# A change to a kernel

A Trainium2 kernel in raw Bass. Each change is traced through the code before it is run; then its result is given, and at the end why.

## The inputs

From the reference program:

~~~python
D_MODEL = 1024
BATCH = 1
SEQ = 512
DEPTH = 2
GRID_W = 64
CTX_LEN = 256
FOUR_GROUPS = 4
FOUR_GC = D_MODEL // 8
FOUR_WIDTH = FOUR_GROUPS * FOUR_GC
NA_HEADS = 8
NA_HEAD_DIM = D_MODEL // 16
NA_WIDTH = NA_HEADS * NA_HEAD_DIM
NA_WIN_ROWS = 8
NA_WIN_COLS = 16
POOL_SIZES = (2, 4, 8, 16)
POOL_GC = D_MODEL // len(POOL_SIZES)
MLP_HIDDEN = 4 * D_MODEL
N_MOD = 6
RMS_EPS = 1e-6
N_EVEN = (DEPTH + 1) // 2
N_ODD = DEPTH // 2
DEPTH_2 = 1
ATTN_HEAD_DIM = 64
ATTN_Q_HEADS = 16
ATTN_KV_HEADS = 2
ATTN_GROUP = ATTN_Q_HEADS // ATTN_KV_HEADS
ATTN_WIDTH = ATTN_Q_HEADS * ATTN_HEAD_DIM
ATTN_KV_WIDTH = ATTN_KV_HEADS * ATTN_HEAD_DIM
WINDOW = 128
ATTN_BLOCK = 128
HGRN_EXPAND = 128
HGRN_HEADS = D_MODEL // HGRN_EXPAND
HGRN_K = HGRN_EXPAND
HGRN_V = D_MODEL // HGRN_HEADS
HGRN_KEY_WIDTH = HGRN_HEADS * HGRN_K
HGRN_WIDTH = HGRN_HEADS * HGRN_V
CHUNK = 64
FFN_HIDDEN = -(-(8 * D_MODEL) // (3 * 256)) * 256
EPS = 1e-6
NEG_INF = -1e30
IN_WIDTH = sum(IN_SPLITS)
def setup_inputs(seed=0):
    out = dict(first_inputs(seed))
    for name, value in second_inputs(seed + 1).items():
        if name != "x":
            out[name + "_2"] = value
    return out
def setup_inputs(seed=0):
    import zlib
    import numpy as np
    out = dict(_drawn_inputs(seed))
    spreads = {}
    factors = {'norm1_g': 5.946,
     'q_norm_g': 8.0,
     'k_norm_g': 8.0,
     'rpb': 8.0,
     'norm_mix_g_2': 4.952,
     'b_in_2': 8.0,
     'attn_sinks_2': 58.927,
     'hgrn_lb_logits_2': 8.0,
     'hgrn_norm_g_2': 8.0,
     'norm_ffn_g_2': 3.247}
    for name, (base, spread) in spreads.items():
        noise = np.random.default_rng([zlib.crc32(name.encode()), seed]).standard_normal(out[name].shape)
        drawn = base * np.exp(spread * noise) if base else spread * noise
        out[name] = __import__('jax').numpy.asarray(drawn.astype(out[name].dtype))
    for name, factor in factors.items():
        out[name] = (out[name] * factor).astype(out[name].dtype)
    return out
~~~

## The kernel

This version passes the check below. Parts that the changes do not touch are left out, as marked.

~~~python
from contextlib import ExitStack
import numpy as np
import concourse.bass as bass
from concourse import mybir
F32 = mybir.dt.float32
F32R = mybir.dt.float32r
ALU = mybir.AluOpType
ACT = mybir.ActivationFunctionType
AX_X = mybir.AxisListType.X
P = 128
D = 1024
KC = D // P
S = 512
L = 256
BC = 256
# ... lines 16 to 21 left out
QT, QC = 4, 16
# ... lines 23 to 29 left out
FIRST, _at = {}, 0
for _name, _n in PLAN:
    FIRST[_name] = _at
    _at += _n
BLOCKS = _at
NORM = {"x": 0, "ctx": 1, "mlp0": 2, "pool": 3, "mlp1": 4, "mix2": 5, "ffn": 6, "final": 7}
# ... lines 36 to 42 left out
C_ID, C_ONH, C_ONE, C_EPS, C_EPSQ, C_ONV, C_SEL, C_END = 0, 128, 256, 257, 258, 259, 387, 389
V_G1, V_G2, V_QG, V_KG, V_MIX, V_FFN, V_FIN, V_PS, V_HG, V_BQ, V_BK, V_BGA, V_BGB, V_BHQ, V_BHF, V_BHG, V_LB, V_SINK, V_END = (
    0, 16, 32, 33, 34, 42, 50, 58, 66, 74, 82, 83, 91, 99, 107, 115, 123, 139, 155)
HG_HEADS = 8
def build_program(nc, t):
    es = ExitStack()
    with es:
# ... lines 50 to 62 left out
        wh = at("wh", [P, 2, KC, BC], F32R, o); o += 16 * KB
        wl = at("wl", [P, 2, KC, BC], F32R, o); o += 16 * KB
# ... lines 65 to 67 left out
        vec = at("vec", [P, V_END + 5], F32, o); o += 640
# ... lines 69 to 101 left out
        sq = at("sq", [P, 2, S], F32, A + 80 * KB)
# ... lines 103 to 106 left out
        sqs1 = at("sqs1", [P, S], F32, A + 72 * KB)
        mask = at("mask", [P, 3, 256], F32, A + 24 * KB)
        acc = at("acc", [P, 2, 2 * BC], F32, A + 88 * KB)
        rrow = at("rrow", [P, 2, P], F32, A + 74 * KB)
        ah = at("ah", [P, KC, S], F32R, A)
        al = at("al", [P, KC, S], F32R, A + 16 * KB)
# ... lines 113 to 156 left out
        fin = at("fin", [P, KC, S], F32, A + 40 * KB)
        bank = [nc.alloc_psum_tensor(f"bank{i}", [P, S], F32) for i in range(8)]
        raw_full = [sem(f"raw_full{i}") for i in range(RAW)]
        split_hi, split_lo = sem("split_hi"), sem("split_lo")
        bank_full = [sem(f"bank_full{i}") for i in range(4)]
        bank_free = [sem(f"bank_free{i}") for i in range(4)]
# ... lines 163 to 169 left out
        sq_summed, sq_ready, sq_added, sum_full, root_ready, rstd_ready, rms_full = (
            sem("sq_summed"), sem("sq_ready"), sem("sq_added"), sem("sum_full"), sem("root_ready"), sem("rstd_ready"), sem("rms_full"))
# ... lines 172 to 196 left out
        hg_in, att_zero = sem("hg_in"), sem("att_zero")
        q_sig, f_sig, k_done, f_lin, f_log = sem("q_sig"), sem("f_sig"), sem("k_done"), sem("f_lin"), sem("f_log")
        cum_ready, diff_ready, ex_done, qd_done, kd_done, qb_done, kr_done = (
            sem("cum_ready"), sem("diff_ready"), sem("ex_done"), sem("qd_done"), sem("kd_done"), sem("qb_done"), sem("kr_done"))
        krt_full, krt_copied, att_full, att_done, upd_full, st_done, oh_full = (
            sem("krt_full"), sem("krt_copied"), sem("att_full"), sem("att_done"), sem("upd_full"), sem("st_done"), sem("oh_full"))
        osq_ready, osum_full, oroot_ready, orstd_ready, on_ready, on_gated, yh_ready = (
            sem("osq_ready"), sem("osum_full"), sem("oroot_ready"), sem("orstd_ready"), sem("on_ready"), sem("on_gated"), sem("yh_ready"))
        y_hi, y_lo, m_hi, m_lo = sem("y_hi"), sem("y_lo"), sem("m_hi"), sem("m_lo")
        gs_ready, gz_ready, zv_ready, z_hi, z_lo, out_ready = (
# ... lines 207 to 212 stand in the diff
        def keys2(n):
            return 2 * P if n else P
        ident = con[:, C_ID:C_ID + P]
        ones_h = con[:, C_ONH:C_ONH + P]
        ones_v = con[:, C_ONV:C_ONV + P]
        sel = con[:, C_SEL:C_SEL + 2]
        one_col = con[:, C_ONE:C_ONE + 1]
        eps_col = con[:, C_EPS:C_EPS + 1]
        epsq_col = con[:, C_EPSQ:C_EPSQ + 1]
        def f32(x):
# ... lines 223 to 229 left out
        def bank_of(b, half):
            return 2 * (b % 2) + half
        def used(b, q=0, per=0):
            return b // 2 + (per // 2) * q if per else b // 2
        def count(b, q=0, per=0):
            return b + per * q if per else b
        def lows(b, quarter=4, q=0, per=0):
            return 4 * b + quarter + 4 * per * q if per else 4 * b + quarter
        def chunks_of(b, per=0):
            return 2 if not per and FIRST["pool"] <= b < FIRST["pool"] + 4 else KC
        def wait_block(eng, b, q=0, per=0):
            eng.wait_ge(bank_full[bank_of(b, 1)], used(b, q, per) + 1)
# ... lines 242 to 249 left out
        def hn_wait(eng, i):
# ... lines 251 to 253 left out
            else:
                b = {"k": 2, "q": 4}[kind] + m // 2
                eng.wait_ge(bank_full[bank_of(b, m % 2)], used(b) + 1)
# ... lines 257 to 263 left out
        def added(name):
            return 6 * (NORM[name] - 2 - (NORM[name] > NORM["mlp1"]))
        def norm_sqs(name):
            return sqs0 if name == "ctx" else sqs1
        def norm_banks(name):
            return bank[6], bank[7]
# ... lines 270 to 279 left out
        def plain(name):
            return (mh, ml) if name == "mix2" else (ah, al)
        def plain_gain(name, k):
# ... lines 283 to 285 left out
            return vec[:, c:c + 1]
# ... lines 287 to 313 left out
        def _(sp):
            def load(b, src, q=0, per=0, nk=KC):
                if per or b >= RAW:
                    sp.wait_ge(split_hi, lows(b - RAW, 4, q, per))
                    sp.wait_ge(split_lo, lows(b - RAW, 4, q, per))
                sp.dma_start(raw[:, b % RAW, 0:nk, :], src).then_inc(raw_full[b % RAW], 16)
# ... lines 320 to 329 left out
            sp.dma_start(vec[:, 0:V_END], t["vecs"]).then_inc(const_in, 16)
# ... lines 331 to 384 left out
            for g in range(FG):
                load(b0 + g, t["w_pool"][g], nk=2)
# ... lines 387 to 403 left out
            for dst, src in ((cmask, "cmask"), (bhrow, "bhrow")):
                sp.dma_start(dst[:], t[src]).then_inc(hg_in, 16)
            b0 = FIRST["hgrn"]
            with sp.Fori(0, 4) as q:
                for j in range(4):
                    load(b0 + j, t["w_hg"][4 * q + j], q, 4)
            for j in range(8):
                load(FIRST["gb"] + j, t["w_gb"][j] if j < 4 else t["w_bb"][j - 4])
            for j in range(4):
                load(FIRST["wout2"] + j, t["w_out2"][j])
            b0 = FIRST["ffn"]
            with sp.Fori(0, 2) as q:
                for j in range(12):
                    src = t["w_gu"][8 * q + j] if j < 8 else t["w_dn"][4 * q + j - 8]
# ... lines 418 to 427 stand in the diff
                s = b % RAW
                nk = chunks_of(b, per)
                if part == 1:
                    act.activation(wh[:, b % 2, nk // 2:nk], raw[:, s, nk // 2:nk], ACT.Copy).then_inc(split_hi, 4)
                    return
                act.wait_ge(raw_full[s], 16 * (b // RAW + 1) + 16 * (per // RAW) * q if per else 16 * (b // RAW + 1))
                slot, c = place(b, per)
                if (per or b >= 2) and not c:
                    act.wait_ge(bank_full[bank_of(b, 1)], used(b, q, per))
                if 2 <= b < 4:
                    act.wait_ge(ctx_full, b - 1)
                if part == 0:
                    act.activation(wh[:, b % 2, 0:nk // 2], raw[:, s, 0:nk // 2], ACT.Copy)
                    return
                act.activation(wh[:, slot, c:c + nk], raw[:, s, 0:nk], ACT.Copy).then_inc(split_hi, 4)
            def squares(name, src, ks, n=S):
                i = NORM[name]
                for k in ks:
                    h_wait(act, name, k)
                    if k >= 2:
                        act.wait_ge(sq_added, added(name) + max(k - 2, 1))
                    elif i:
                        act.wait_ge(sum_full, i)
                    act.activation(sq[:, k % 2, 0:n], src[:, k, :], ACT.Square).then_inc(sq_ready, 1)
            def plain_highs(name, ks):
                for k in ks:
# ... lines 454 to 456 left out
                    act.activation(plain(name)[0][:, k, :], h[:, k, :], ACT.Identity, scale=plain_gain(name, k)).then_inc(xhi_ready, 1)
            def statistics(name, ks):
                for k in ks:
                    squares(name, h, (k,))
                    if name in EARLY:
                        plain_highs(name, (k,))
            def root(name, n=S):
                i = NORM[name]
                act.wait_ge(sum_full, i + 1)
                out, c = (rrow[:, 0, :], P) if name not in ("x", "ctx") else (rc[:, 0, 0:n // P], n // P)
                act.activation(out, norm_banks(name)[0][:, 0:c], ACT.Sqrt, bias=eps_col, scale=P / D).then_inc(root_ready, 1)
            def highs(name, shift, hi, n=S, beside=None, between=None):
                i = NORM[name]
                for k in range(KC):
                    if beside is not None and k in (2, 3):
                        split(beside, part=k - 2)
                    if between is not None and k == 6:
# ... lines 474 to 477 left out
                    if shift is None:
                        ins = act.activation(hi[:, k, :], tt[:, k % 2, 0:n], ACT.Copy)
                    else:
                        ins = act.activation(hi[:, k, :], tt[:, k % 2, 0:n], ACT.Identity, bias=shift(k))
# ... lines 482 to 485 left out
            for k in range(KC):
                h_wait(act, "x", k)
                act.activation(sqx[:, k, :], h[:, k, :], ACT.Square).then_inc(sq_ready, 1)
            split(0)
            root("x")
# ... lines 491 to 493 left out
            def squares_ctx(ks):
                for k in ks:
                    h_wait(act, "ctx", k)
                    act.activation(sqc[:, k, :], ctxT[:, k, :], ACT.Square).then_inc(sq_ready, 1)
            rows_out(0)
            for k in range(KC):
                act.wait_ge(t_ready, k + 1)
                act.activation(uh[:, k, :], tt[:, k % 2, :], ACT.Identity, bias=mx[:, k, 0, 0:1]).then_inc(uhi_ready, 1)
# ... lines 502 to 509 left out
            root("ctx", L)
            highs("ctx", lambda k: mx[:, k, 0, 1:2], uch, L)
            def hn_square(i):
# ... lines 513 to 515 left out
                act.activation(sq[:, i % 2], hn_place(i)[0], ACT.Square).then_inc(hsq_ready, 1)
            def hn_root(i):
# ... lines 518 to 520 left out
                if HN[i][0] == "q":
                    act.activation(tt[:, i % 2], bank[6][:], ACT.Sqrt, bias=epsq_col, scale=float(DH)).then_inc(hroot_ready, 1)
                else:
                    act.activation(tt[:, i % 2], bank[6][:], ACT.Sqrt, bias=eps_col).then_inc(hroot_ready, 1)
            for b in range(8):
# ... lines 526 to 533 left out
                for half in range(2):
# ... lines 535 to 541 left out
                    if b < 2:
                        act.wait_ge(bank_full[bi], used(b) + 1)
                        act.activation(vnat[:, 2 * half:2 * half + 2, BC * b:BC * b + BC],
                                       bank[bi][:].rearrange("p (a n) -> p a n", a=2), ACT.Copy).then_inc(bank_free[bi], 1)
                    if b >= 6:
                        act.wait_ge(bank_full[bi], used(b) + 1)
# ... lines 548 to 595 left out
            def mlp(layer, after):
                b0 = FIRST[f"mlp{layer}"]
                def group(q, last=False, first=False):
                    for j in range(8):
                        for half in range(2 if j < 4 else 0):
                            bi, m = bank_of(b0 + j, half), 2 * j + half
                            if first and j == 0:
# ... lines 603 to 605 left out
                                act.activation(r1[:, m % 2], tt[:, half], ACT.Relu, bias=ccol[:, half:half + 1]).then_inc(first_done, 1)
# ... lines 607 to 656 left out
            for j in range(5):
                for half in range(2 if j < 4 else 1):
                    bi = bank_of(b0 + j, half)
                    out, col = (aqT[:, 2 * j + half, :], V_BQ + 2 * j + half) if j < 4 else (akT[:], V_BK)
                    if j == 0:
                        act.wait_ge(bank_free[bi], used(b0) + 1)
                        act.activation(out, tt[:, half], ACT.Identity, bias=vec[:, col:col + 1]).then_inc(first_done, 1)
                        continue
                    act.wait_ge(bank_full[bi], used(b0 + j) + 1)
                    act.activation(out, bank[bi][:], ACT.Identity, bias=vec[:, col:col + 1]).then_inc(bank_free[bi], 1)
# ... lines 667 to 683 left out
            def o2_high(c):
                act.wait_ge(o2_full, 4 * c + 4)
                act.activation(ah[:, c, :], bank[c % 2][:], ACT.Copy).then_inc(o2_hi, 1)
# ... lines 687 to 704 left out
            def gate_b(g):
                b = FIRST["gb"] + g
                for half in range(2):
                    bi, m = bank_of(b, half), 2 * g + half
                    act.wait_ge(bank_full[bi], used(b) + 1)
                    act.activation(GB_GATE[g][:, half], bank[bi][:], ACT.Sigmoid, bias=vec[:, V_BGB + m:V_BGB + m + 1]).then_inc(bank_free[bi], 1)
            def head_exps(n):
                act.wait_ge(diff_ready, 2 * n + 1)
                act.activation(ex[:, 1], ex[:, 0], ACT.Exp, scale=-1.0).then_inc(ex_done, 1)
# ... lines 714 to 720 left out
            def head_gate(n):
                b, half = g_block(n), n % 2
                act.wait_ge(bank_full[bank_of(b, half)], used(b) + 1)
                if n >= 2:
                    act.wait_ge(yh_ready, n - 1)
                act.activation(hg[:, n % 2], bank[bank_of(b, half)][:], ACT.Sigmoid, bias=vec[:, V_BHG + n:V_BHG + n + 1]).then_inc(bank_free[bank_of(b, half)], 1)
            def head_q(n):
                b = qf_block(n)
                act.wait_ge(bank_full[bank_of(b, 0)], used(b) + 1)
                if n:
                    act.wait_ge(bank_free[bank_of(b - 2, 0)], used(b - 2) + 1)
                act.activation(sgm[:], bank[bank_of(b, 0)][:], ACT.Sigmoid, bias=vec[:, V_BHQ + n:V_BHQ + n + 1]).then_inc(q_sig, 1)
# ... lines 733 to 737 left out
            def head_f(n):
                b = qf_block(n)
                bi = bank_of(b, 1)
                act.wait_ge(bank_full[bi], used(b) + 1)
                if n:
                    act.wait_ge(cum_ready, n)
                act.activation(lf[:], bank[bi][:], ACT.Sigmoid, bias=vec[:, V_BHF + n:V_BHF + n + 1]).then_inc(f_sig, 1)
                if n >= 2:
                    act.wait_ge(kr_done, n - 1)
                act.activation(hk[:, n % 2], bank[bi][:], ACT.Sigmoid, bias=lbs[:, 2, n:n + 1], scale=-1.0).then_inc(bank_free[bi], 1)
# ... lines 748 to 750 left out
            def head_square(n):
# ... lines 752 to 754 left out
                act.activation(osq[:], bank[5][:], ACT.Square).then_inc(osq_ready, 1)
            def head_root(n):
# ... lines 757 to 759 left out
                act.activation(ort[:], bank[4][:], ACT.Sqrt, bias=eps_col).then_inc(oroot_ready, 1)
# ... lines 761 to 787 left out
            for k in range(KC):
# ... lines 789 to 791 left out
                act.activation(ah[:, k, :], yh[:, k, :], ACT.Copy).then_inc(y_hi, 1)
# ... lines 793 to 801 left out
            for j in range(4):
                split(FIRST["wout2"] + j + 1)
                if j:
                    statistics("ffn", (2 * j - 2, 2 * j - 1))
            statistics("ffn", (6,))
            split(FIRST["ffn"] + 1)
            statistics("ffn", (7,))
            root("ffn")
            highs("ffn", None, uh)
            b0 = FIRST["ffn"]
            def gate_units(j, n, q=0, per=0, n_per=0):
                for half in range(2):
# ... lines 814 to 816 left out
                    act.wait_ge((bank_free if scaled else bank_full)[bi], used(b, q, per) + 1)
                    act.wait_ge(gz_ready, SQ0 + (n + half - 1 + n_per * q if per else n + half - 1))
                    act.activation(gs[:, half], tt[:, half] if scaled else bank[bi][:], ACT.Sigmoid).then_inc(gs_ready, 1)
            for j in range(24):
                if j % 12 < 8 and j % 2 == 0:
                    gate_units(j, j - 4 * (j // 12))
                if j:
                    split(b0 + j + 2)
            for j in range(10):
                if j < 6 and j % 2 == 0:
                    gate_units(24 + j, 16 + j)
                if j < 8:
                    split(b0 + 24 + j + 2)
# ... lines 830 to 837 stand in the diff
                pool.wait_ge(split_hi, lows(b, 4, q, per))
                nk = chunks_of(b, per)
                slot, c = place(b, per)
                for k in range(0, nk, 2):
                    pool.tensor_tensor(wl[:, slot, c + k:c + k + 2], raw[:, b % RAW, k:k + 2], f32(wh[:, slot, c + k:c + k + 2]), ALU.subtract).then_inc(split_lo, 8 // nk)
            def add_squares(name, ks, n=S):
                i, sqs = NORM[name], norm_sqs(name)
                for k in ks:
                    if k == 0:
                        continue
                    pool.wait_ge(sq_ready, 8 * i + k + 1)
                    if k == 1:
                        if i:
                            pool.wait_ge(sum_full, i)
                        pool.tensor_tensor(sqs[:, 0:n], sq[:, 0, 0:n], sq[:, 1, 0:n], ALU.add).then_inc(sq_added, 1)
                    else:
                        pool.wait_ge(sq_added, added(name) + k - 1)
                        pool.tensor_tensor(sqs[:, 0:n], sqs[:, 0:n], sq[:, k % 2, 0:n], ALU.add).then_inc(sq_added, 1)
            split(0)
            split(1)
            for k in range(1, KC):
                pool.wait_ge(sq_ready, KC + k + 1)
                if k > 1:
                    pool.wait_ge(c_added, k - 1)
                pool.tensor_tensor(sqc[:, k, :], sqc[:, k - 1, :], sqc[:, k, :], ALU.add).then_inc(c_added, 1)
            def fold(g):
# ... lines 864 to 867 left out
                pool.tensor_tensor(ff[:, g, 0, 1:256], up, down, ALU.add)
# ... lines 869 to 882 left out
            for i, (hp, w) in enumerate(PAIRS):
# ... lines 884 to 887 left out
                for e in range(2):
                    if i >= 2:
                        pool.wait_ge(smax, 2 * (i - 2) + e + 1)
                    pool.tensor_tensor(tm[:, i % 2, e, 0:256].rearrange("p (j c) -> p j c", c=WIN),
                                       tab[:, ROWS * (2 * hp + e):ROWS * (2 * hp + e) + ROWS, TOFF[w]:TOFF[w] + WIN],
                                       mask[:, TMASK[w], :].rearrange("p (j c) -> p j c", c=WIN), ALU.add).then_inc(tm_ready, 1)
# ... lines 894 to 917 left out
            for b in range(FIRST["gb"], FIRST["ffn"]):
                split(b + 1)
                if b > FIRST["wout2"]:
                    k = 2 * (b - FIRST["wout2"] - 1)
                    add_squares("ffn", (k, k + 1))
            add_squares("ffn", (6,))
            with pool.Fori(0, 2) as q:
                for j in range(12):
                    split(FIRST["ffn"] + j + 1, q, 12)
# ... lines 927 to 933 left out
        def _(pe):
            def passes(out, ah_, al_, bh, bl, first, last):
                pe.matmul(out, ah_, bh, start=first, stop=False)
                pe.matmul(out, ah_, bl, start=False, stop=False)
                return pe.matmul(out, al_, bh, start=False, stop=last)
            def product(b, xh, xl, q=0, per=0, nk=KC, ready=None, after=None):
                if per:
                    pe.wait_ge(split_lo, lows(b, 4, q, per))
                order = [(k, half) for k in range(nk) for half in range(2)] if ready else [(k, half) for half in range(2) for k in range(nk)]
                for k, half in order:
                    bi = bank_of(b, half)
                    if k == 0 and (per or b >= 2):
                        pe.wait_ge(bank_free[bi], used(b, q, per))
                    if ready and not half:
                        ready(k)
                    if not per and not half and k % 2 == 0:
                        pe.wait_ge(split_lo, lows(b, 4 if k + 2 == nk else k // 2 + 1))
                    w = slice(P * half, P * half + P)
                    last = passes(bank[bi][:], wh[:, b % 2, k, w], wl[:, b % 2, k, w], xh[:, k, :], xl[:, k, :], k == 0, k == nk - 1)
                    if k == nk - 1:
                        last.then_inc(bank_full[bi], 1)
                        if after:
                            after(half)
            def chunk(b, k, xh, xl):
                if k % 2 == 0:
                    pe.wait_ge(split_lo, lows(b, 4 if k + 2 == KC else k // 2 + 1))
                for half in range(2):
# ... lines 961 to 965 left out
                    if k == KC - 1:
                        last.then_inc(bank_full[bi], 1)
            def normed(name):
                return lambda k: pe.wait_ge(ulo_ready, 8 * NORM[name] + k + 1)
            def product_by_token(b, first=0, nk=KC, ready=None):
                c = place(b)[1]
                for half in range(2):
# ... lines 973 to 975 left out
                    for a in range(2):
                        tok = slice(P * (2 * half + a), P * (2 * half + a) + P)
                        for k in range(nk):
                            if half == 0 and a == 0:
                                if ready:
                                    ready(first + k)
                                if k % 2 == 0:
                                    pe.wait_ge(split_lo, lows(b, k // 2 + 1 if nk == KC else 4))
                            last = passes(bank[bi][:, BC * a:BC * a + BC], uh[:, first + k, tok], ul[:, first + k, tok], wh[:, b % 2, c + k, :], wl[:, b % 2, c + k, :], k == 0, k == nk - 1)
                    last.then_inc(bank_full[bi], 1)
            def keep_clock(n):
                for _ in range(n):
                    pe.matmul(bank[5][:, 0:P], ident, ident, start=True, stop=True)
# ... lines 989 to 992 left out
            def row_sum(k):
                pe.wait_ge(sq_ready, 8 * NORM["mlp1"] + k + 1)
# ... lines 995 to 998 left out
            def norm_sum(name, n=S):
# ... lines 1000 to 1003 left out
                else:
                    pe.wait_ge(sq_added, added(name) + 6)
                    rows(sums_, norm_sqs(name), True, False)
                    pe.wait_ge(sq_ready, 8 * i + 8)
                    last = rows(sums_, sq[:, 1], False, True)
                last.then_inc(sum_full, 1)
            def norm_spread(name, n=S):
                i, rms = NORM[name], norm_banks(name)[1]
                pe.wait_ge(rstd_ready, i + 1)
# ... lines 1013 to 1018 left out
            def normalise(name, n=S):
                norm_sum(name, n)
                if name not in ("x", "ctx"):
                    keep_clock(2)
                norm_spread(name, n)
                if name not in ("x", "ctx"):
                    keep_clock(8)
            def first_product(name, b):
                def ready(k):
# ... lines 1028 to 1065 left out
            def chunk_products(b, k):
                pe.wait_ge(split_lo, lows(b, k // 2 + 1))
                pe.wait_ge(ulo_ready, k + 1)
                for half in range(2):
                    bi = bank_of(b, half)
                    for a in range(2):
                        tok = slice(P * (2 * half + a), P * (2 * half + a) + P)
# ... lines 1073 to 1121 left out
            for b in range(2):
                for a in range(2):
                    tok = slice(P * a, P * a + P)
# ... lines 1125 to 1265 left out
            def mlp(layer):
                b0, i = FIRST[f"mlp{layer}"], NORM[f"mlp{layer}"]
                def group(q, first=False):
                    for j in range(8):
# ... lines 1270 to 1273 left out
                        else:
                            product(b0 + j, ah, al, q, 8,
                                    ready=(lambda k: pe.wait_ge(a_lo, SQ0 + 32 * layer + k + 1 + 8 * q)) if j == 4 else None)
# ... lines 1277 to 1312 left out
            def half_and_half(b, first_by_token, q=0, per=0):
                pe.wait_ge(split_lo, lows(b, 4, q, per))
                for half in range(2):
# ... lines 1316 to 1318 left out
                    if half == (0 if first_by_token else 1):
                        for a in range(4):
                            tok = slice(P * a, P * a + P)
# ... lines 1322 to 1326 left out
                    last.then_inc(bank_full[bi], 1)
            half_and_half(b0 + 4, False)
            def scores2(i):
# ... lines 1330 to 1337 left out
                ks = P * max(0, n - 1)
# ... lines 1339 to 1360 left out
            def gate_part(i):
                g = i // 4
                b, half = FIRST["ga"] + g // 2, g % 2
                if i % 4 == 0:
                    pe.wait_ge(split_lo, lows(b))
# ... lines 1366 to 1371 left out
                if i % 4 == 3:
                    last.then_inc(bank_full[bank_of(b, half)], 1)
# ... lines 1374 to 1393 left out
            for j in range(5, 8):
                product(FIRST["ga"] + j, ah, al)
            def attend(n):
# ... lines 1397 to 1402 left out
                for a in range(4):
                    w = slice(P * a, P * a + P)
# ... lines 1405 to 1409 left out
                for a in range(4):
                    last = pe.transpose(bank[4][:, P * a:P * a + P], ex[:, 3, P * a:P * a + P], ident)
                last.then_inc(krt_full, 1)
            def updates(n):
# ... lines 1414 to 1416 left out
                for j in range(8):
                    r = slice(64 * (j % 2), 64 * (j % 2) + 64)
# ... lines 1419 to 1421 left out
            def outputs(n):
# ... lines 1423 to 1425 left out
                for a in range(4):
                    w = slice(P * a, P * a + P)
                    pe.matmul(bank[5][:, w], hv[:, n // 2 % 2, a, P * (n % 2):P * (n % 2) + P], att[:, w], start=True, stop=False)
                    for j in (2 * a, 2 * a + 1):
                        c = slice(64 * j, 64 * j + 64)
                        last = pe.matmul(bank[5][:, c], st[:, j, :], qb[:, c], start=False, stop=(j % 2 == 1))
                last.then_inc(oh_full, 1)
            def out_sum(n):
                pe.wait_ge(osq_ready, n + 1)
                pe.matmul(bank[4][:], ones_v, osq[:], start=True, stop=True).then_inc(osum_full, 1)
            def unit(b, half):
                pe.wait_ge(split_lo, lows(b))
                bi = bank_of(b, half)
                pe.wait_ge(bank_free[bi], used(b))
                if b < FIRST["gb"] and (b - FIRST["hgrn"]) % 4 == 1:
                    for a in range(2):
                        tok = slice(P * (2 * half + a), P * (2 * half + a) + P)
                        for k in range(KC):
                            last = passes(bank[bi][:, BC * a:BC * a + BC], uh[:, k, tok], ul[:, k, tok], wh[:, b % 2, k, :], wl[:, b % 2, k, :], k == 0, k == KC - 1)
                else:
                    w = slice(P * half, P * half + P)
                    for k in range(KC):
                        last = passes(bank[bi][:], wh[:, b % 2, k, w], wl[:, b % 2, k, w], uh[:, k, :], ul[:, k, :], k == 0, k == KC - 1)
                last.then_inc(bank_full[bi], 1)
# ... lines 1450 to 1463 left out
            for j in range(2, 8):
                if j < 4:
                    product(FIRST["gb"] + j, uh, ul)
                else:
                    product(FIRST["gb"] + j, ah, al, ready=(lambda k: pe.wait_ge(y_lo, k + 1)) if j == 4 else None)
            for j in range(4):
                product(FIRST["wout2"] + j, uh, ul, ready=(lambda k: pe.wait_ge(m_lo, k + 1)) if j == 0 else None)
            b0 = FIRST["ffn"]
            first_product("ffn", b0)
            for q in range(2):
                for j in range(1 - q, 12):
                    if j < 8:
                        product(b0 + 12 * q + j, uh, ul, ready=normed("ffn") if not q and j == 1 else None)
                    else:
                        product(b0 + 12 * q + j, ah, al, ready=(lambda k: pe.wait_ge(z_lo, k + 1 + 8 * q)) if j == 8 else None)
            for j in range(10):
# ... lines 1480 to 1487 stand in the diff
                i, c = NORM[name], n // P
                dve.wait_ge(root_ready, i + 1)
                if i:
                    dve.wait_ge(rms_full, i)
                if name not in ("x", "ctx"):
                    dve.reciprocal(rrow[:, 1, :], rrow[:, 0, :]).then_inc(rstd_ready, 1)
                else:
                    dve.reciprocal(rc[:, 1, 0:c], rc[:, 0, 0:c]).then_inc(rstd_ready, 1)
            def columns_ready(u):
                dve.wait_ge(mod0_full, u + 1)
                b = bmod[:, u:u + 9:8].rearrange("p (e a) -> p e a", a=1)
                dve.tensor_tensor(mx[:, u], bank[4 + u % 2][:, 2 * P:2 * P + 4].rearrange("p (e a) -> p e a", a=2), b.to_broadcast([P, 2, 2]), ALU.add).then_inc(mod0_ready, 1)
                dve.wait_ge(mod0_ready, u + 1)
                out = gm[:, 0:2, :].rearrange("p a k -> p (a k)")[:, 2 * u:2 * u + 2]
                dve.scalar_tensor_tensor(out, mx[:, u, 1], 1.0, vec[:, V_G1 + u:V_G1 + u + 1].to_broadcast([P, 2]), ALU.add, ALU.mult).then_inc(gx_ready, 1)
                dve.wait_ge(gx_ready, u + 1)
            def norm(name, src, gain, shift, hi, lo, n=S):
                i, rms = NORM[name], norm_banks(name)[1]
                dve.wait_ge(rms_full, i + 1)
                def scaled(k):
                    if k >= 2:
                        dve.wait_ge(ulo_ready, 8 * i + k - 1)
                    dve.scalar_tensor_tensor(tt[:, k % 2, 0:n], src[:, k, :], gain(k), rms[:, 0:n], ALU.mult, ALU.mult).then_inc(t_ready, 1)
                def low(k):
                    dve.wait_ge(uhi_ready, 8 * i + k + 1)
                    if shift is None:
                        ins = dve.tensor_tensor(lo[:, k, :], tt[:, k % 2, 0:n], f32(hi[:, k, :]), ALU.subtract)
                    else:
                        ins = dve.scalar_tensor_tensor(lo[:, k, :], tt[:, k % 2, 0:n], shift(k), f32(hi[:, k, :]), ALU.add, ALU.subtract)
# ... lines 1517 to 1531 left out
            def plain_lows(name, ks):
                hi, lo = plain(name)
                for k in ks:
                    dve.wait_ge(xhi_ready, 8 * EARLY[name] + k + 1)
                    dve.scalar_tensor_tensor(lo[:, k, :], h[:, k, :], plain_gain(name, k), f32(hi[:, k, :]), ALU.mult, ALU.subtract).then_inc(xlo_ready, 1)
            def first_scale(name, b):
                for half in range(2):
                    bi = bank_of(b, half)
                    dve.wait_ge(bank_full[bi], used(b) + 1)
                    if half == 0:
                        dve.wait_ge(rsb_ready, EARLY[name] + 1)
                        dve.wait_ge(ulo_ready, 8 * NORM[name] + 8)
                    dve.tensor_tensor(tt[:, half], bank[bi][:], rsb[:], ALU.mult).then_inc(bank_free[bi], 1)
            def gain_of(n, scale, g):
                dve.scalar_tensor_tensor(gm[:, n, :], scale, 1.0, g, ALU.add, ALU.mult).then_inc(gain_ready, 1)
                dve.wait_ge(gain_ready, n - 1)
            def mod_sum(m, q=0, per=0):
# ... lines 1549 to 1551 left out
                if m % 2 == 0:
# ... lines 1553 to 1556 left out
                    dve.tensor_scalar(a, part[:, 0], csil[:, 0, 0:1], None, ALU.mult).then_inc(macc, 1)
                for k in range(1 - m % 2, 4):
                    dve.wait_ge(macc, n + k)
                    dve.scalar_tensor_tensor(a, part[:, k], csil[:, k0 + k, 0:1], a, ALU.mult, ALU.add).then_inc(macc, 1)
            def mod_store(p, q=0, per=0):
# ... lines 1562 to 1568 left out
                dve.tensor_tensor(out, mod_bank(p)[:, 0:4], b, ALU.add).then_inc(mcol_used, 1)
# ... lines 1570 to 1574 left out
            for k in range(1, KC):
                dve.wait_ge(sq_ready, k + 1)
                if k > 1:
                    dve.wait_ge(x_added, k - 1)
                dve.tensor_tensor(sqx[:, k, :], sqx[:, k - 1, :], sqx[:, k, :], ALU.add).then_inc(x_added, 1)
# ... lines 1580 to 1584 left out
            def hn_scale(i):
                src, free, out = hn_place(i)
                dve.wait_ge(hroot_ready, i + 1)
                dve.reciprocal(tt[:, i % 2], tt[:, i % 2]).then_inc(hrstd_ready, 1)
                dve.wait_ge(hrstd_ready, i + 1)
                if HN[i][0] != "q":
                    dve.scalar_tensor_tensor(out, src, vec[:, V_KG:V_KG + 1], tt[:, i % 2], ALU.mult, ALU.mult).then_inc(free, 1)
# ... lines 1592 to 1629 left out
            def normalise(i):
                dve.wait_ge(p_exp, 2 * i + 2)
                dve.reciprocal(stat[:, 9 + 10 * (i % 2), :], stat[:, 7 + 10 * (i % 2), :]).then_inc(p_recip, 1)
                dve.wait_ge(p_recip, i + 1)
                for e in range(2):
                    x = sc[:, i % 3, e, :]
                    dve.tensor_scalar(x, x, stat[:, 9 + 10 * (i % 2), e:e + 1], None, ALU.mult).then_inc(p_norm, 1)
            def o_low(hp):
                dve.wait_ge(o_hi, hp + 1)
                for w in range(QT):
                    out = by_column(ul[:, 4 + hp, :], QC * w, QC)
                    src = bank[2 + hp % 2][:, P * w:P * w + P].rearrange("p (r c) -> p r c", c=QC)
# ... lines 1642 to 1651 left out
            def add_to_h(b, m, gate, q=0, per=0):
                bi = bank_of(b, m % 2)
                dve.wait_ge(bank_full[bi], used(b, q, per) + 1)
# ... lines 1655 to 1773 left out
            def gate_out(g):
                b, half = FIRST["ga"] + g // 2, g % 2
                dve.wait_ge(bank_full[bank_of(b, half)], used(b) + 1)
                dve.tensor_scalar(merged[:, g, :], bank[7][:], vec[:, V_BGA + g:V_BGA + g + 1], None, ALU.add).then_inc(bank_free[bank_of(b, half)], 1)
# ... lines 1778 to 1788 left out
            for j in range(4):
                for half in range(2):
                    b, m = FIRST["ga"] + 4 + j, 2 * j + half
                    bi = bank_of(b, half)
                    dve.wait_ge(bank_full[bi], used(b) + 1)
                    dve.wait_ge(ga_open, m + 1)
                    dve.tensor_tensor(merged[:, m, :], bank[bi][:], merged[:, m, :], ALU.mult).then_inc(bank_free[bi], 1)
# ... lines 1796 to 1798 left out
            def second_branch():
                for j in range(4):
                    for half in range(2):
                        b, m = FIRST["gb"] + 4 + j, 2 * j + half
                        bi = bank_of(b, half)
                        dve.wait_ge(bank_full[bi], used(b) + 1)
# ... lines 1805 to 1808 left out
                        dve.tensor_tensor(mt[:, half], bank[bi][:], GB_GATE[j][:, half], ALU.mult).then_inc(bank_free[bi], 1)
                        dve.wait_ge(bank_free[bi], used(b) + 1)
                        dve.tensor_tensor(merged[:, m, :], merged[:, m, :], mt[:, half], ALU.add).then_inc(merged_ready, 1)
# ... lines 1812 to 1814 left out
            def head_out(n):
# ... lines 1816 to 1818 left out
                dve.tensor_tensor(onum[:], onum[:], hg[:, n % 2], ALU.mult).then_inc(on_gated, 1)
                dve.wait_ge(oroot_ready, n + 1)
                dve.reciprocal(ort[:], ort[:]).then_inc(orstd_ready, 1)
                dve.wait_ge(orstd_ready, n + 1)
                dve.wait_ge(on_gated, n + 1)
                dve.tensor_tensor(yh[:, n, :], onum[:], ort[:], ALU.mult).then_inc(yh_ready, 1)
            def head_decay(n):
# ... lines 1826 to 1828 left out
                dve.tensor_tensor(ex[:, 0], hq[:, s], ex[:, 0], ALU.mult).then_inc(qd_done, 1)
                dve.tensor_tensor(ex[:, 1], hk[:, s], ex[:, 1], ALU.mult).then_inc(kd_done, 1)
                dve.wait_ge(ex_done, 4 * n + 4)
                dve.tensor_tensor(ex[:, 3], hk[:, s], ex[:, 3], ALU.mult).then_inc(kr_done, 1)
                if n:
                    dve.wait_ge(oh_full, n)
                dve.tensor_tensor(qb[:], hq[:, s], ex[:, 2], ALU.mult).then_inc(qb_done, 1)
            def head_q(n):
# ... lines 1837 to 1840 left out
                dve.scalar_tensor_tensor(hq[:, n % 2], bank[bank_of(b, 0)][:], vec[:, V_BHQ + n:V_BHQ + n + 1], sgm[:], ALU.add, ALU.mult).then_inc(bank_free[bank_of(b, 0)], 1)
# ... lines 1842 to 1844 left out
            def head_f(n):
                dve.wait_ge(f_sig, n + 1)
                dve.tensor_scalar(lf[:], lf[:], lbs[:, 1, n:n + 1], lbs[:, 0, n:n + 1], ALU.mult, ALU.add).then_inc(f_lin, 1)
            def head_k(n):
                b = qf_block(n)
                dve.wait_ge(bank_free[bank_of(b, 1)], used(b) + 1)
                dve.tensor_scalar(hk[:, n % 2], hk[:, n % 2], lbs[:, 1, n:n + 1], None, ALU.mult).then_inc(k_done, 1)
            def head_scan(n):
# ... lines 1853 to 1855 left out
                dve.tensor_tensor_scan(cum[:], rmask[:], lf[:], 0.0, ALU.mult, ALU.add).then_inc(cum_ready, 1)
# ... lines 1857 to 1861 left out
                dve.tensor_tensor(ex[:, 0].rearrange("p (j t) -> p j t", t=64), c, c[:, :, 31:32].to_broadcast([P, 8, 64]), ALU.subtract).then_inc(diff_ready, 1)
                dve.tensor_tensor(ex[:, 3].rearrange("p (j t) -> p j t", t=64), c[:, :, 63:64].to_broadcast([P, 8, 64]), c, ALU.subtract).then_inc(diff_ready, 1)
            def head_states(n):
                dve.wait_ge(upd_full, n + 1)
                dve.tensor_copy(st[:, 1, :], bank[6][:, 0:P]).then_inc(st_done, 1)
                for j in range(1, 7):
                    dve.wait_ge(st_done, 7 * n + j)
                    dve.scalar_tensor_tensor(st[:, j + 1, :], st[:, j, :], ex[:, 2, 64 * j + 63:64 * j + 64], bank[6 + j % 2][:, P * (j // 2):P * (j // 2) + P],
                                             ALU.mult, ALU.add).then_inc(st_done, 1)
            def pair_values(n, half):
                b, i = v_block(n), n // 2
                bi = bank_of(b, half)
                dve.wait_ge(bank_full[bi], used(b) + 1)
# ... lines 1875 to 1877 left out
                dve.tensor_tensor(hv[:, i % 2, 2 * half:2 * half + 2, :], bank[bi][:].rearrange("p (a n) -> p a n", a=2), row.to_broadcast([P, 2, BC]), ALU.add)\
                   .then_inc(bank_free[bi], 1)
            def head_copy(n):
                dve.wait_ge(osq_ready, n + 1)
                dve.tensor_scalar(onum[:], bank[5][:], vec[:, V_HG + n:V_HG + n + 1], None, ALU.mult).then_inc(on_ready, 1)
# ... lines 1883 to 1913 left out
            for k in range(KC):
                dve.wait_ge(y_hi, k + 1)
                dve.tensor_tensor(al[:, k, :], yh[:, k, :], f32(ah[:, k, :]), ALU.subtract).then_inc(y_lo, 1)
            second_branch()
            for j in range(4):
                for half in range(2):
                    add_to_h(FIRST["wout2"] + j, 2 * j + half, None)
                    if j:
                        plain_lows("ffn", (2 * j - 2 + half,))
            plain_lows("ffn", (6, 7))
            norm_factor("ffn")
            norm("ffn", h, lambda k: vec[:, V_FFN + k:V_FFN + k + 1], None, uh, ul)
            b0 = FIRST["ffn"]
            dve.memset(stat[:, 4, 0:1], 0.0).then_inc(gz_ready, SQ0)
            def hidden(j, n, m0):
                for half in range(2):
# ... lines 1930 to 1932 left out
                    dve.tensor_tensor(gz[:, half], tt[:, half] if n == 0 else bank[bi][:], gs[:, half], ALU.mult).then_inc(gz_ready, 1)
# ... lines 1934 to 1937 left out
                for half in range(2):
                    bi, c, m = bank_of(b0 + j + 1, half), n + half, m0 + half
                    dve.wait_ge(bank_full[bi], used(b0 + j + 1) + 1)
                    dve.tensor_tensor(gz[:, half], bank[bi][:], gz[:, half], ALU.mult).then_inc(bank_free[bi], 1)
                    dve.wait_ge(bank_free[bi], used(b0 + j + 1) + 1)
                    dve.tensor_copy(ah[:, m], gz[:, half]).then_inc(z_hi, 1)
                    dve.wait_ge(z_hi, c + 1)
                    dve.tensor_tensor(al[:, m], gz[:, half], f32(ah[:, m]), ALU.subtract).then_inc(z_lo, 1)
                    dve.memset(stat[:, 0, 1:2], 0.0).then_inc(zv_ready, 1)
            dve.memset(stat[:, 4, 1:2], 0.0).then_inc(zv_ready, SQ0)
            first_scale("ffn", b0)
            for q in range(2):
                for j in range(0, 8, 2):
                    hidden(12 * q + j, 8 * q + j, j)
                for j in range(8, 12):
                    for half in range(2):
                        add_to_h(b0 + 12 * q + j, 2 * (j - 8) + half, None)
# ... lines 1955 to 1966 stand in the diff
def by_feature(v):
    v = np.asarray(v).reshape(-1, P)
    return np.ascontiguousarray(v.T)
def layout(i):
    f = np.float32
    t = {}
    t["xT"] = i["x"][0].T.reshape(KC, P, S).transpose(1, 0, 2)
    t["ctxT"] = i["ctx"][0].T.reshape(KC, P, L).transpose(1, 0, 2)
    t["c_cols"] = np.stack([i["c"][0].reshape(KC, P).T, i["c_ctx"].reshape(KC, P).T], axis=2)
    t["w_modf"] = blocks(i["w_mod"][0][:, :2048].reshape(D, 2, KC, P).transpose(0, 2, 1, 3).reshape(D, 2048))
    t["w_modr"] = np.concatenate([i["w_mod"][0][:, 2048:], i["w_mod"][1]], axis=1).reshape(2, 4, P, 20, 2 * BC).transpose(3, 0, 2, 1, 4).reshape(40, P, 4, 2 * BC)
# ... lines 1978 to 1982 left out
    for l in range(2):
        t[f"w1_{l}"] = blocks(i["w_mlp1"][l])
        t[f"w2_{l}"] = np.concatenate([blocks(i["w_mlp2"][l][D * q:D * q + D]) for q in range(4)])
# ... lines 1986 to 1988 left out
    aq, akv, hq, hf, hi, hg, ga, gb = (slice(x, y) for x, y in zip((0, 1024, 1280, 2304, 3328, 4352, 5376, 6400), (1024, 1280, 2304, 3328, 4352, 5376, 6400, 7424)))
# ... lines 1990 to 1998 left out
    q_, f_, v_, g_ = (w[:, x].reshape(D, 4, 2, P) for x in (hq, hf, hi, hg))
    t["w_hg"] = blocks(np.stack([q_[:, :, 0], f_[:, :, 0], v_[:, :, 0], v_[:, :, 1], q_[:, :, 1], f_[:, :, 1], g_[:, :, 0], g_[:, :, 1]], axis=2).reshape(D, 4 * D))
    t["w_out2"] = blocks(i["w_out_2"][0])
    gate, up = (i[n][0].reshape(D, 11, 1, BC) for n in ("w_ffn_gate_2", "w_ffn_up_2"))
    t["w_gu"] = blocks(np.concatenate([gate, up], axis=2).reshape(D, 22 * BC))
    down = np.zeros((3 * D, D), f)
    down[:2816] = i["w_ffn_down_2"][0]
    t["w_dn"] = np.concatenate([blocks(down[D * g:D * g + D]) for g in range(3)])
# ... lines 2007 to 2066 left out
~~~

## The check

Each version is built for the chip and then run in the instruction-level simulator with its race detector on. The run must end, and the outputs must be finite and agree with the reference within bounds. A version can fail by a data race, a semaphore race, a deadlock, NaN or inf, wrong values, a read of memory that it has not written, or a refusal by the build. The simulator fills memory that was never written with NaN and refuses most reads of bytes that still belong to an earlier tile.

## Change 1, to the kernel above

~~~diff
--- before.py
+++ after.py
@@ -207,6 +207,7 @@
             sem("gs_ready"), sem("gz_ready"), sem("zv_ready"), sem("z_hi"), sem("z_lo"), sem("out_ready"))
         out_done = sem("out_done")
         S_BANKS = [(4, 5), (0, 1)]
+        FIN_BANKS = [(bank[6], bank[7]), (bank[0], bank[1])]
         S2_BANKS = [(4, 5), (2, 3)]
         TAIL2 = [(0, 1), (2, 3), (4, 5), ()]
         ITEMS2 = [(c, n) for c in range(KC) for n in range(4)]
@@ -418,10 +419,12 @@
                     load(b0 + j, src, q, 12)
             for j in range(10):
                 load(b0 + 24 + j, t["w_gu"][16 + j] if j < 6 else t["w_dn"][8 + j - 6, :, 0:6, :], nk=KC if j < 6 else 6)
-            for k in range(KC):
-                sp.wait_ge(out_ready, k + 1)
-                sp.dma_start(t["out"][:, k, :], fin[:, k, :]).then_inc(out_done, 16)
-            sp.wait_ge(out_done, 16 * KC)
+            for half in range(2):
+                for k in range(KC):
+                    tok = slice(S // 2 * half, S // 2 * half + S // 2)
+                    sp.wait_ge(out_ready, KC * half + k + 1)
+                    sp.dma_start(t["out"][:, k, tok], fin[:, k, tok]).then_inc(out_done, 16)
+            sp.wait_ge(out_done, 32 * KC)
         @block.scalar
         def _(act):
             def split(b, q=0, per=0, part=None):
@@ -830,8 +833,17 @@
                 if j == 9:
                     act.activation(rc[:, 0, 0:1], eps_col, ACT.Sqrt)
                 if j >= 6:
-                    squares("final", h, (2 * (j - 6), 2 * (j - 6) + 1))
-            root("final")
+                    squares("final", h, (2 * (j - 6), 2 * (j - 6) + 1) if j < 9 else (6,))
+            act.wait_ge(sq_added, added("final") + 5)
+            bi = bank_of(FIRST["ffn"] + 33, 1)
+            for t in range(2):
+                r, tok = slice(64 * t, 64 * t + 64), slice(S // 2 * t, S // 2 * t + S // 2)
+                act.wait_ge(bank_free[bi], used(FIRST["ffn"] + 33) + 1 + t)
+                act.activation(sq[:, 1, tok], h[:, KC - 1, tok], ACT.Square).then_inc(sq_ready, 1)
+            for t in range(2):
+                r = slice(64 * t, 64 * t + 64)
+                act.wait_ge(sum_full, NORM["final"] + 1 + t)
+                act.activation(rrow[r, 0, :], FIN_BANKS[t][0][r, 0:P], ACT.Sqrt, bias=eps_col[r], scale=P / D).then_inc(root_ready, 1)
         @block.gpsimd
         def _(pool):
             def split(b, q=0, per=0):
@@ -1480,8 +1492,45 @@
                 if j < 6:
                     product(b0 + 24 + j, uh, ul)
                 else:
-                    product(b0 + 24 + j, ah, al, nk=6, ready=(lambda k: pe.wait_ge(z_lo, 16 + k + 1)) if j == 6 else None)
-            normalise("final")
+                    if j < 9:
+                        product(b0 + 24 + j, ah, al, nk=6, ready=(lambda k: pe.wait_ge(z_lo, 16 + k + 1)) if j == 6 else None)
+            def last_part(half, tok, ks):
+                b = b0 + 33
+                bi = bank_of(b, half)
+                w = slice(P * half, P * half + P)
+                for k in ks:
+                    last = passes(bank[bi][:, tok], wh[:, b % 2, k, w], wl[:, b % 2, k, w], ah[:, k, tok], al[:, k, tok], k == 0, k == 5)
+                return last
+            def final_sum(t):
+                if t == 0:
+                    pe.wait_ge(sq_added, added("final") + 6)
+                else:
+                    for half in range(2):
+                        pe.wait_ge(bank_free[bank_of(b0 + 32, half)], used(b0 + 32) + 1)
+                pe.wait_ge(sq_ready, 8 * NORM["final"] + 8 + t)
+                for src in (sqs1, sq[:, 1]):
+                    for a in (2 * t, 2 * t + 1):
+                        last = pe.matmul(FIN_BANKS[t][0][32 * a:32 * a + 32, 0:P], ones_v[:, 0:32], src[:, P * a:P * a + P], start=src is sqs1, stop=src is not sqs1, skip_group_check=True)
+                last.then_inc(sum_full, 1)
+            def final_spread(t):
+                pe.wait_ge(rstd_ready, NORM["final"] + 1 + t)
+                r = slice(64 * t, 64 * t + 64)
+                for a in (2 * t, 2 * t + 1):
+                    last = pe.matmul(FIN_BANKS[t][1][:, P * a:P * a + P], ident[r, 32 * a:32 * a + 1].to_broadcast([64, P]), rrow[r, 1, :], start=True, stop=True)
+                last.then_inc(rms_full, 1)
+            for k in (1, 3, 5):
+                pe.wait_ge(split_lo, lows(b0 + 33, 4 if k == 5 else k // 2 + 1))
+            for half in range(2):
+                pe.wait_ge(bank_free[bank_of(b0 + 33, half)], used(b0 + 33))
+            last_part(0, slice(0, S), range(6)).then_inc(bank_full[bank_of(b0 + 33, 0)], 1)
+            last_part(1, slice(0, S // 2), range(6)).then_inc(bank_full[bank_of(b0 + 33, 1)], 1)
+            last_part(1, slice(S // 2, S), range(4))
+            final_sum(0)
+            last_part(1, slice(S // 2, S), range(4, 6)).then_inc(bank_full[bank_of(b0 + 33, 1)], 1)
+            final_spread(0)
+            final_sum(1)
+            keep_clock(2)
+            final_spread(1)
         @block.vector
         def _(dve):
             def norm_factor(name, n=S):
@@ -1955,12 +2004,30 @@
             for j in range(0, 6, 2):
                 hidden(24 + j, 16 + j, j)
             for j in range(6, 10):
-                for half in range(2):
+                for half in range(2 if j < 9 else 1):
                     add_to_h(b0 + 24 + j, 2 * (j - 6) + half, None)
-            norm_factor("final")
-            dve.wait_ge(rms_full, NORM["final"] + 1)
-            for k in range(KC):
-                dve.scalar_tensor_tensor(fin[:, k, :], h[:, k, :], vec[:, V_FIN + k:V_FIN + k + 1], norm_banks("final")[1][:], ALU.mult, ALU.mult).then_inc(out_ready, 1)
+            def last_add(t):
+                bi, tok = bank_of(b0 + 33, 1), slice(S // 2 * t, S // 2 * t + S // 2)
+                dve.wait_ge(bank_full[bi], used(b0 + 33) + 1 + t)
+                dve.tensor_tensor(h[:, KC - 1, tok], bank[bi][:, tok], h[:, KC - 1, tok], ALU.add).then_inc(bank_free[bi], 1)
+            def final_factor(t):
+                r = slice(64 * t, 64 * t + 64)
+                dve.wait_ge(root_ready, NORM["final"] + 1 + t)
+                dve.reciprocal(rrow[r, 1, :], rrow[r, 0, :]).then_inc(rstd_ready, 1)
+            def final_out(t, ks):
+                tok = slice(S // 2 * t, S // 2 * t + S // 2)
+                dve.wait_ge(rms_full, NORM["final"] + 1 + t)
+                for k in ks:
+                    dve.wait_ge(bank_free[bank_of(b0 + 24 + 6 + k // 2, k % 2)], used(b0 + 24 + 6 + k // 2) + 1 + (t if k == KC - 1 else 0))
+                    dve.scalar_tensor_tensor(fin[:, k, tok], h[:, k, tok], vec[:, V_FIN + k:V_FIN + k + 1], FIN_BANKS[t][1][:, tok], ALU.mult, ALU.mult).then_inc(out_ready, 1)
+            last_add(0)
+            dve.wait_ge(rms_full, NORM["final"])
+            final_factor(0)
+            last_add(1)
+            final_out(0, range(4))
+            final_factor(1)
+            final_out(0, range(4, KC))
+            final_out(1, range(KC))
 def blocks(w, kc=KC):
     rows, cols = w.shape
     return np.ascontiguousarray(w.reshape(rows // P, P, cols // BC, BC).transpose(2, 1, 0, 3))
~~~

### Trace

1. The diff, in order.
   - `FIN_BANKS`: token half 0 uses banks 6 and 7, half 1 uses banks 0 and 1.
   - SP: sixteen stores of 256 tokens, `out_ready` up to 16, `out_done` up to 256.
   - ACT: squares of chunk 7 by token half into `sq[:, 1, tok]`, then two roots into `rrow[r, 0]`, with r = 0:64 and 64:128.
   - PE: block `b0 + 33` split by `last_part`, then `final_sum` and `final_spread` per half.
   - DVE: `last_add`, `final_factor` and `final_out` per half.

2. SP counts. `out_ready` reaches 8 from `final_out(0, ...)` and 16 from `final_out(1, ...)`. SP waits for 8*half + k + 1, in the order DVE produces. Sixteen stores of 16 give 256 = 32 * KC. Does the wait for 32*KC leave anything out? It does not: it needs every store's full increment.

3. ACT squares. `sq[:, 1]` last held chunk 5, and Pool's add for k = 5 brings `sq_added` to added + 5. The new wait is `added("final") + 5`, so the slot is free. For h chunk 7, ACT waits `bank_free[bi]` for used + 1 + t, and `last_add(t)` raises exactly that count. `h[:, 7, 0:256]` and `h[:, 7, 256:512]` are disjoint, so `last_add(1)` does not disturb the square of half 0. `sq_ready` goes to 8i + 8 and then 8i + 9, the values `final_sum(t)` awaits.

4. Name `t` in the ACT body. The loop makes `t` local to that function. The printed ACT lines never index the dict `t`; omitted lines cannot be judged, so nothing is charged here.

5. Sums and roots. `final_sum(0)` waits for `added + 6`, so `sqs1` holds chunks 0 to 6, and `sq[:, 1]` adds chunk 7. For a = 0, 1 the output is partitions 0:32 and 32:64 of bank 6; for a = 2, 3 it is partitions 64:96 and 96:128 of bank 0. Starts are quadrant-aligned. The `start` of a = 1 clears bits only in its own quadrant, so the a = 0 sum survives (the Trainium skill, PSUM page: the zero region is the bank times the quadrants written). ACT reads rows 0:64 of bank 6 after `sum_full` reaches i + 1, and rows 64:128 of bank 0 after i + 2.

6. Spread. The stationary is `ident[r, 32*a:32*a+1]` broadcast to [64, 128], the moving `rrow[r, 1, :]`. For a = 2, column 64 selects partition 64, which lies in r. For a = 1, partition 32 lies in 0:64. Rows 0:64 of `rrow` are written by ACT and DVE before `rstd_ready`, rows 64:128 before the second count. Every operand row is written first. Stationary and moving start on the same partition.

7. Banks 0 and 1 for half 1. `final_sum(1)` waits `bank_free` of both halves of `b0 + 32` at used + 1. Those are banks 0 and 1 if `b0` is even; PLAN is left out, so that parity is not shown. With it, block `b0 + 33` is in banks 2 and 3. The finding below does not depend on it, since it uses `bank_of(b0 + 33, 1)` throughout.

8. Call X the bank `bank_of(b0 + 33, 1)`, and u = `used(b0 + 33)`. PE runs:
   - `last_part(1, slice(0, S // 2), range(6)).then_inc(bank_full[bank_of(b0 + 33, 1)], 1)`, so `bank_full` becomes u + 1.
   - `last_part(1, slice(S // 2, S), range(4))`, twelve matmuls into columns 256:512 of X on all 128 partitions.
   
   DVE, in `last_add(0)`, waits `bank_full[bi]` for u + 1 and then runs `dve.tensor_tensor(h[:, KC - 1, tok], bank[bi][:, tok], ...)`, reading columns 0:256 of X on all 128 partitions. The question is whether anything keeps PE out of X while that read runs.

9. Waits on PE between the increment and the twelve matmuls: none. The `bank_free` wait for both halves stands before `last_part(0, ...)`, at value u, and covers only the preceding block. The `split_lo` waits also stand before it. The first wait after the increment is in `final_sum(0)`, behind the twelve matmuls. DVE in turn has no wait on those matmuls before `last_add(0)`: u + 1 is reached first, and u + 2 comes only at the end of `range(4, 6)`. The read and the writes are therefore unordered in both directions.

10. Do disjoint columns excuse this? The byte ranges do not overlap: columns 0:256 are bytes 0 to 1023 of the 2 KiB bank, columns 256:512 bytes 1024 to 2047. But the Trainium skill's PSUM page says a TensorE write with a VectorE access in one bank and quadrant at once raises `PSUM_COLLISION` even for disjoint columns. All four quadrants are shared. PE has twelve matmuls of 256 columns to run straight after the increment, and DVE is released by that increment. If DVE has finished its adds for `b0 + 32` and the first half of `b0 + 33`, the overlap is direct. A delayed DVE would only move it or possibly miss it; no line orders it.

11. The later group in X. Its first matmul has `start` true and clears the bits of X, but the first half's group is already complete and its data stay. The last two chunks, `range(4, 6)`, add onto columns 256:512, whose bits remain set, because `final_sum(0)` writes bank 6. Values are right apart from the collision. The `range(4, 6)` matmuls do follow `last_add(0)`: `final_sum(0)` needs the ACT square, which needs `bank_free` at u + 1. That chain protects only those six matmuls, not the earlier twelve.

12. Remaining places. `last_add(1)` reads X after u + 2, when PE has finished with it. `final_out(0)` reads bank 7 while PE writes banks 0 and 1: separate banks. `keep_clock` uses bank 5. `final_out(1)` waits `rms_full` at i + 2. The cross-engine waits form no cycle: `last_add(0)`, square 0, sum 0, root 0, factor 0, spread 0, then half 1 follows the same way. `fin` is written after `rms_full`, behind all products on PE.

13. Weighing. Counts, values and progress hold on the printed lines. The one fault is the unordered pair in steps 8 to 10, `last_add(0)` reading bank X beside twelve PE writes to it. It is met before any output is stored, and a check that treats PSUM by bank should report it. The leftover doubt is whether the detector tracks banks or only bytes. The forecast is a PSUM bank conflict.

Verdict before the run: it fails with a data race (chance of passing: 17 in 100).

### Result

The version failed with a data race.

~~~text
PsumBankConflict: PSUM bank conflict (core 0): DVE READ(bank1) and the earlier PE WRITE(bank1) both use PSUM bank 1, partitions 0-31, and nothing orders them: the earlier instruction is PE instruction #9102 and engine DVE is only synchronized with PE instructions through #9090.
Prior Instruction I-12079 :  PE Matmult out=[dt.float32@bank1_set+256:[[512, 128], [1, 256]]] in=[dt.float32r@ah_102_set+1792:[[4096, 128], [1, 256]], dt.float32r@wl_57_set+896:[[4096, 128], [1, 128]]] start_tensor_calc=False stop_tensor_calc=False tile_size=(128, 128) tile_position=(0, 0) 
Current Instruction I-14734 : DVE TensorTensor wait:S[bank_full1]>=78 out=[dt.float32@h_49_set+3584:[[4096, 128], [1, 256]]] in=[dt.float32@bank1_set:[[512, 128], [1, 256]], dt.float32@h_49_set+3584:[[4096, 128], [1, 256]]] op=AluOpType.add  update:S[bank_free1]++1
~~~

## Trying a fix

Steps 8 to 10 found it: PE #9102 writes bank1 columns 256:512, while DVE, synchronized through #9090, reads columns 0:256. PE needs `last_add(0)`'s count. Step 12 also missed a cycle: `final_factor(0)` needs a root queued behind square 1, which needs the later `last_add(1)`.

~~~diff
--- before.py
+++ after.py
@@ -1525,4 +1525,5 @@
             last_part(0, slice(0, S), range(6)).then_inc(bank_full[bank_of(b0 + 33, 0)], 1)
             last_part(1, slice(0, S // 2), range(6)).then_inc(bank_full[bank_of(b0 + 33, 1)], 1)
+            pe.wait_ge(bank_free[bank_of(b0 + 33, 1)], used(b0 + 33) + 1)
             last_part(1, slice(S // 2, S), range(4))
             final_sum(0)
@@ -2023,6 +2024,6 @@
             last_add(0)
             dve.wait_ge(rms_full, NORM["final"])
+            last_add(1)
             final_factor(0)
-            last_add(1)
             final_out(0, range(4))
             final_factor(1)
~~~

PE now enters bank 1 again only after `last_add(0)`, whose own input count is raised before the new wait. With `last_add(1)` ahead of `final_factor(0)`, ACT can finish square 1 and reach root 0. Block `b0 + 33` uses banks 0 and 1, which `final_sum(1)` and `final_spread(1)` reuse, but `sq_ready` orders both after `last_add(1)`. The remaining risk is a left-out line, such as the aliasing of `fin`. Chance of passing: 88 in 100.

The patched version passed the check.

The run confirms that the two edits together pass; it tested neither alone, and the patched version was not run on a chip. Both cure rather than quiet. The new wait gives up the overlap of `last_add(0)` with the twelve matmuls on the second token half, but keeps the split by halves. For the cycle, ACT could instead issue root 0 before its second square.

## Why change 1 failed

The deciding rule, from the Trainium skill's PSUM page, is that two engines may not use one bank and quadrant at once, even at disjoint columns; where the accesses meet in time, a chip raises `PSUM_COLLISION` and the read can return wrong data. Before the change, `product` raised `bank_full` only after a half's last matmul. The cycle follows from the second rule that each engine issues in program order, so a wait holds back everything behind it.

The trace in hindsight. The forecast was right, and by the real cause: steps 8 to 10 decided it. The result settles step 13's doubt: the detector objects to disjoint columns of one bank.

Step 12 is false where it says "The cross-engine waits form no cycle". Its chain puts root 0 before half 1, but ACT issues both squares first, so square 1, `last_add(1)`, `final_factor(0)` and root 0 wait on each other. Step 13's "progress hold" is false for the same cycle. The race was reported first, so no run showed the cycle by itself; it follows from the printed lines, and the patched version lacks it.

Step 7 rested on the left-out PLAN. The message gives `bank_full1` and slot 0 of `wl`, so `b0 + 33` is even and uses banks 0 and 1, the opposite of its "if `b0` is even" case; `b0 + 32` uses banks 2 and 3. So the wait in `final_sum(1)` on `b0 + 32` does not guard banks 0 and 1; `sq_ready` does, since it follows `last_add(1)`. With this parity step 12 is also false where it says that at u + 2 PE "has finished with it": X is bank 1, which `final_spread(1)` writes again, safely after `last_add(1)`. Step 8 was right to keep the finding free of that parity.

To carry over. When a product is split by columns so that a reader can start early, check that the remaining matmuls go to another PSUM bank or quadrant, or that a wait orders them and the reader. When its tail is split in halves, walk each engine's issue order for both halves together, since a chain that holds for one half can be a cycle across two.
